# A change to a kernel

A Trainium2 kernel in raw Bass. Each change is traced through the code before it is run; then its result is given, and at the end why.

## The inputs

From the reference program:

~~~python
D_MODEL = 1024
BATCH = 1
SEQ = 1024
DEPTH = 1
N_META = 16
HEAD_DIM = 64
CONF_HEADS = 8
SC_HEADS = 8
CONF_W = CONF_HEADS * HEAD_DIM
SC_W = SC_HEADS * HEAD_DIM
MIX_W = CONF_W + SC_W
PROJ_W = 2 * CONF_W + 3 * SC_W
CONF_KERNEL = 31
SC_KERNEL = 3
N_GROUPS = 4
EXPERTS_PER_GROUP = 8
N_EXPERTS = N_GROUPS * EXPERTS_PER_GROUP
TOP_K_EXPERT = 2
D_EXPERT = 512
MOE_BLOCK = 256
EPS = 1e-6
kernel_name = "hymba_conformer_shortconv_hier_moe"
_drawn_inputs = setup_inputs
def setup_inputs(seed: int = 0) -> dict:
    key = jax.random.key(seed)
    ks = jax.random.split(key, 20)
    f32 = jnp.float32
    nrm = lambda k, shape, scale: jax.random.normal(k, shape, f32) * scale
    return {
        "x": nrm(ks[0], (BATCH, SEQ, D_MODEL), 1.0),
        "meta_tokens": nrm(ks[1], (N_META, D_MODEL), 1.0),
        "norm_mix_g": 1.0 + nrm(ks[2], (DEPTH, D_MODEL), 0.02),
        "w_in": nrm(ks[3], (DEPTH, D_MODEL, PROJ_W), D_MODEL ** -0.5),
        "conf_dw_w": nrm(ks[4], (DEPTH, CONF_KERNEL, CONF_W), CONF_KERNEL ** -0.5),
        "conf_dw_b": nrm(ks[5], (DEPTH, CONF_W), 0.02),
        "conf_ln_g": 1.0 + nrm(ks[6], (DEPTH, CONF_W), 0.02),
        "conf_ln_b": nrm(ks[7], (DEPTH, CONF_W), 0.02),
        "sc_conv_w": nrm(ks[8], (DEPTH, SC_KERNEL, SC_W), SC_KERNEL ** -0.5),
        "w_out": nrm(ks[9], (DEPTH, MIX_W, D_MODEL), MIX_W ** -0.5),
        "norm_ffn_g": 1.0 + nrm(ks[10], (DEPTH, D_MODEL), 0.02),
        "w_router_group": nrm(ks[11], (DEPTH, D_MODEL, N_GROUPS), D_MODEL ** -0.5),
        "b_router_group": nrm(ks[12], (DEPTH, N_GROUPS), 0.01),
        "w_router_expert": nrm(ks[13], (DEPTH, D_MODEL, N_EXPERTS), D_MODEL ** -0.5),
        "b_router_expert": nrm(ks[14], (DEPTH, N_EXPERTS), 0.01),
        "w_exp_gate": nrm(ks[15], (DEPTH, N_EXPERTS, D_MODEL, D_EXPERT), D_MODEL ** -0.5),
        "w_exp_up": nrm(ks[16], (DEPTH, N_EXPERTS, D_MODEL, D_EXPERT), D_MODEL ** -0.5),
        "w_exp_down": nrm(ks[17], (DEPTH, N_EXPERTS, D_EXPERT, D_MODEL), D_EXPERT ** -0.5),
        "final_norm_g": 1.0 + nrm(ks[18], (D_MODEL,), 0.02),
    }
def setup_inputs(seed=0):
    import zlib
    import numpy as np
    out = dict(_drawn_inputs(seed))
    spreads = {}
    factors = {'conf_ln_g': 3.148,
     'conf_ln_b': 3.46,
     'norm_ffn_g': 2.668,
     'b_router_group': 5.206,
     'b_router_expert': 5.513,
     'final_norm_g': 2.913}
    for name, (base, spread) in spreads.items():
        noise = np.random.default_rng([zlib.crc32(name.encode()), seed]).standard_normal(out[name].shape)
        drawn = base * np.exp(spread * noise) if base else spread * noise
        out[name] = __import__('jax').numpy.asarray(drawn.astype(out[name].dtype))
    for name, factor in factors.items():
        out[name] = (out[name] * factor).astype(out[name].dtype)
    return out
~~~

## The kernel

This version passes the check below. Parts that the changes do not touch are left out, as marked.

~~~python
import concourse.bass as bass
from concourse import mybir
from concourse.alu_op_type import AluOpType as ALU
ACT = mybir.ActivationFunctionType
AX = mybir.AxisListType
F32 = mybir.dt.float32
F32R = mybir.dt.float32r
I32 = mybir.dt.int32
U32 = mybir.dt.uint32
P = 128
D = 1024
KD = D // P
META = 16
SEQ = 1024
NT = SEQ // P
TG = META + SEQ
CW = 512
NJ = CW // P
TAPS, STAPS = 31, 3
HELP = 12
PAD = TAPS - 1 - META
ROLES = 5
GL, UU, CC, VV, BB = range(ROLES)
NX = 4
BLK = [(0, 348), (348, 346), (694, 346)]
NCH = TAPS + 3 + STAPS
CB, LG, LB, SW = TAPS, TAPS + 1, TAPS + 2, TAPS + 3
NG, NEG = 4, 8
NE = NG * NEG
NL = NG + NE
F = 512
KF = F // P
GUC, DNC = 8, 4
NC = GUC + DNC
AHEAD = DNC
RING = 6
MAXB = 2 * SEQ // P
MAX_LAST = NE + MAXB - 2
SLOTS = MAX_LAST + 4
EPS = 1e-6
OOB = 4096
class Tally:
    def __init__(self, eng, sem):
        self.eng, self.sem, self.n, self.term = eng, sem, 0, None
    def value(self):
        return self.n if self.term is None else self.term + self.n
    def step(self, ins):
        ins.then_inc(self.sem, 1)
        self.n += 1
        self.eng.wait_ge(self.sem, self.value())
    def loop(self, i, per, first=0):
        self.saved, self.per, self.first = self.n, per, first
        self.term = (i - first) * per if first else i * per
    def end(self, trips):
        assert self.n - self.saved == self.per, (self.n - self.saved, self.per)
        self.n = self.saved + self.per * trips
        self.term = None
def trunk(nc, x, meta, w_in, chan, g_mix, w_out, g_ffn, w_rt, b_rt, w_gate, w_up, w_down, g_fin, out):
    hn_rows = nc.dram_tensor("hn_rows", (SEQ, D), F32).ap()
    y_rows = nc.dram_tensor("y_rows", (2 * SEQ, D), F32).ap()
    R1, R2, R3, R4, ST, SM = 0, 66560, 107520, 140288, 157056, 206208
    base0 = (nc.sbuf_base + 31) // 32 * 32
    def at(name, shape, dt, offset):
        return nc.alloc_sbuf_tensor_at(name, shape, dt, offset=base0 + offset)
    class Bump:
        def __init__(self, start, end):
            self.o, self.end = start, end
        def __call__(self, name, shape, dt=F32):
            n = 4
            for s in shape[1:]:
                n *= s
            t = at(name, shape, dt, self.o)
            self.o += (n + 31) // 32 * 32
            assert self.o <= self.end, (name, self.o, self.end)
            return t
# ... lines 76 to 97 left out
    x_res = r("x_res", [P, 2, D])
    std = at("std", [P, 2, 512], F32, r.o)
    rstd = at("rstd", [P, 2, 512], F32, r.o + 4096)
    hn = r("hn", [P, 2, D])
    hn_t = r("hn_t", [P, KD, P])
    g_ffn_b = r("g_ffn_b", [P, D])
    r = Bump(R4, ST)
    tri = r("tri", [P, P])
    ones = r("ones", [P, P])
    tri_r = r("tri_r", [P, P], F32R)
    ones_r = r("ones_r", [P, P], F32R)
    iota_r = r("iota_r", [P, P])
    iota_s = r("iota_s", [P, SLOTS])
    part = r("part", [P, 1])
    rev = r("rev", [P, NEG])
    thr = r("thr", [P, 7, NE])
    asg_id = r("asg_id", [P, 2, NT])
    a1 = r("a1", [P, NT, NG, NEG])
    a2 = r("a2", [P, NT, NG, NEG])
    a12 = r("a12", [P, NT, NE], F32R)
    dest = r("dest", [P, NT, NE])
    prod = r("prod", [P, NT, NE])
    more = r("more", [P, 7, NE])
    b_sq = r("b_sq", [P, D])
    r = Bump(R2, R3)
    one_r = r("one_r", [P, 2 * NT, P], F32R)
    one_s = r("one_s", [P, 2 * NT, SLOTS])
    val_s = r("val_s", [P, 2 * NT, 3, SLOTS], F32R)
    g_sh = r("g_sh", [P, NT, NG])
    g_ex = r("g_ex", [P, NT, NG])
    g_one = r("g_one", [P, NT, NG])
    g_key = r("g_key", [P, NT, NG])
    sel = r("sel", [P, NT, NEG])
# ... lines 131 to 136 left out
    wk_hi = r("wk_hi", [P, 2, NT], F32R)
    wk_lo = r("wk_lo", [P, 2, NT], F32R)
    w_inv = r("w_inv", [P, SLOTS])
    dd = r("dd", [P, 2, NT])
    dd_i = r("dd_i", [P, 2, NT], I32)
    sl_i = r("sl_i", [P, 2, NT], I32)
    ro_i = r("ro_i", [P, 2, NT], I32)
    sl_f = r("sl_f", [P, 2, NT])
    ro_f = r("ro_f", [P, 2, NT])
    nblk = r("nblk", [P, NE])
    s_end = r("s_end", [P, NE])
    s_beg = r("s_beg", [P, NE])
    junk = r("junk", [P, NE])
    tab = r("tab", [P, 1])
    raw = at("raw", [P, ST // 4 + NC * D], F32, R1)
    ring = [at(f"ring{i}", [P, 2, D], F32R, R1 + NC * D * 4 + 8 * D * i if i < 2 else R2 + 8 * D * (i - 2)) for i in range(RING)]
    xt_hi = at("xt_hi", [P, KD, P], F32R, R2 + 8 * D * (RING - 2))
    xt_lo = at("xt_lo", [P, KD, P], F32R, R2 + 8 * D * (RING - 2) + D * 4)
    r = Bump(R4, ST)
    ht_hi = r("ht_hi", [P, KF, P], F32R)
# ... lines 157 to 163 left out
    f_sq = r("f_sq", [P, D])
    g_fin_b = at("g_fin_b", [P, D], F32, R2 + 8 * D * (RING - 2))
    stage = at("stage", [P, NC, D], F32, ST)
    tap_mul = [at(f"tap_mul{i}", [P, SEQ], F32, ST + (1 + i) * D * 4) for i in range(2)]
    tap_sum = at("tap_sum", [P, SEQ], F32, ST + 3 * D * 4)
    r = Bump(SM, SM + 6624)
    ident = r("ident", [P, P])
    ones_cw = r("ones_cw", [P, P])
    chan_sb = r("chan_sb", [P, NJ * NCH])
    logit = r("logit", [P, NT, NL])
    w_rt_sb = r("w_rt_sb", [P, KD, NL])
    b_rt_b = r("b_rt_b", [P, NL])
    stat = r("stat", [P, 3, 32])
    eps = r("eps", [P, 1])
    gidx = r("gidx", [P, SLOTS], I32)
    sidx = r("sidx", [P, SLOTS], I32)
    wgt = r("wgt", [P, SLOTS])
    gidx_cur = r("gidx_cur", [P, 1], I32)
    sidx_cur = r("sidx_cur", [P, 1], I32)
    slot_expert = r("slot_expert", [1, SLOTS], I32)
    slot_even = r("slot_even", [1, SLOTS], I32)
    expert_last = r("expert_last", [1, NE], I32)
    ps = nc.alloc_psum_tensor("ps", [P, 8, 512], F32)
    def sem(name):
        return nc.alloc_semaphore(name)
    param_in = [sem(f"param_in{i}") for i in range(5)]
    g2_in = sem("g2_in")
    g3_in = sem("g3_in")
# ... lines 192 to 195 left out
    hn_out = [sem(f"hn_out{i}") for i in range(2)]
# ... lines 197 to 227 left out
    ml_done = sem("ml_done")
    op_done = sem("op_done")
    h_done = sem("h_done")
    hroot = sem("hroot")
    hn_done = sem("hn_done")
    hturned = sem("hturned")
    hnt_done = sem("hnt_done")
    rt_done = sem("rt_done")
    lg_done = sem("lg_done")
    exp_in = sem("exp_in")
    exp_out = sem("exp_out")
    a_ready = sem("a_ready")
    ranks = sem("ranks")
    inv_in = sem("inv_in")
    inv_out = sem("inv_out")
    tab_in = sem("tab_in")
    tab_out = sem("tab_out")
    tables = sem("tables")
    part_h = sem("part_h")
    part_l = sem("part_l")
    used = sem("used")
    idx_ok = sem("idx_ok")
    xg_zero = sem("xg_zero")
    gathered = sem("gathered")
    xt_done = sem("xt_done")
    xt_h = sem("xt_h")
    xt_l = sem("xt_l")
    sil_done = sem("sil_done")
    hid_done = sem("hid_done")
    ht_done = sem("ht_done")
    ht_h = sem("ht_h")
# ... lines 259 to 266 left out
    EV_A, EV_D = 6, 9
    WO_SLOT = [5, 6, 7, 8, 9, 10, 11, 0]
    A0C, BC, FC = 0, 9, 17
    def bank(q, b):
        return ps[:, (3 * q + b) % 8, :]
    def rows(t):
        return mix[:, :, bass.ds(t * P, P)] if not isinstance(t, int) else mix[:, :, t * P:(t + 1) * P]
    def raw_chunk(even, c):
        if isinstance(even, int):
            o = even * (ST // 4) + c * D
            return raw[:, o:o + D]
        return raw[:, bass.ds(even * (ST // 4) + c * D, D)]
    def half(h):
        return slice(512 * h, 512 * h + 512)
    def quarter(q):
        return slice(256 * q, 256 * q + 256)
    def split8(ap):
        return ap.rearrange("p (k c) -> p k c", c=P)
# ... lines 285 to 287 left out
    def _(sp):
        sp.wait_ge(meta_zero, 1)
        sp.dma_start(x_in[0:META, 0, :], meta).then_inc(x_full[0], 16)
        sp.dma_start(g_mix_b[:], g_mix.partition_broadcast(P)).then_inc(param_in[0], 16)
        for n in range(1, NX):
            sp.dma_start(x_in[:, n, :], x[(n - 1) * P:n * P, :]).then_inc(x_full[n], 16)
        sp.dma_start(stage[:, GL, :], w_in[GL]).then_inc(wi_full[GL], 16)
        for n in range(NX, NT + 1):
            if n == NT:
                sp.dma_start(stage[:, UU, :], w_in[UU]).then_inc(wi_full[UU], 16)
            sp.wait_ge(scaled, n - NX + 1)
            sp.dma_start(x_in[:, n % NX, :], x[(n - 1) * P:n * P, :]).then_inc(x_full[n % NX], 16)
        sp.dma_start(chan_sb[:], chan).then_inc(param_in[1], 16)
        for q in (CC, VV, BB):
            sp.dma_start(stage[:, q, :], w_in[q]).then_inc(wi_full[q], 16)
        for k in range(KD - 1):
            sp.dma_start(stage[:, WO_SLOT[k], :], w_out[k * P:(k + 1) * P, :]).then_inc(wo_full[k], 16)
        sp.dma_start(w_rt_sb[:], w_rt.rearrange("(k p) n -> p k n", p=P)).then_inc(param_in[2], 16)
        sp.dma_start(b_rt_b[:], b_rt.partition_broadcast(P)).then_inc(param_in[3], 16)
        with sp.Fori(0, NJ - 1) as j:
            for q in range(ROLES):
                sp.wait_ge(wi_l, ROLES * j + q + 1)
                sp.dma_start(stage[:, q, :], w_in[bass.ds(ROLES * j + ROLES + q, 1)].rearrange("a p n -> (a p) n")).then_inc(wi_full[q], 16)
        sp.wait_ge(wi_l, ROLES * NJ)
        sp.dma_start(stage[:, WO_SLOT[7], :], w_out[7 * P:8 * P, :]).then_inc(wo_full[7], 16)
        sp.wait_ge(proj, NJ * ROLES * 3)
        sp.dma_start(g_ffn_b[:], g_ffn.partition_broadcast(P)).then_inc(g2_in, 16)
        for t in range(2):
            sp.dma_start(x_res[:, t, :], x[t * P:(t + 1) * P, :]).then_inc(xr_full[t], 16)
        def load_chunk(e, c, even):
            if c < GUC:
                src, k, q = (w_up if c % 2 else w_gate), KD, c // 2
            else:
                src, k, q = w_down, KF, c - GUC
            if isinstance(e, int):
                ap = src[e].rearrange("(p k) f -> p (k f)", k=k)
            else:
                ap = src[bass.ds(e, 1)].rearrange("a (p k) f -> (a p) (k f)", k=k)
            if not isinstance(e, int) or e:
                sp.wait_ge(st_full[c], e * 16)
            sp.dma_start(raw_chunk(even, c), ap[:, q * D:(q + 1) * D]).then_inc(st_full[c], 16)
# ... lines 329 to 332 left out
        with sp.Fori(0, 3) as i:
            for par in range(2):
                sp.wait_ge(hn_done, 2 * i + par + 1)
                sp.dma_start(hn_rows[bass.ds((2 * i + par) * P, P), :], hn[:, par, :]).then_inc(hn_out[par], 16)
                sp.dma_start(x_res[:, par, :], x[bass.ds((2 * i + par + 2) * P, P), :]).then_inc(xr_full[par], 16)
        for t in (6, 7):
            sp.wait_ge(hn_done, t + 1)
            sp.dma_start(hn_rows[t * P:(t + 1) * P, :], hn[:, t % 2, :]).then_inc(hn_out[t % 2], 16)
        sp.wait_ge(op_done, NT)
        for c in range(NC):
            load_chunk(1, c, 0)
        sp.wait_ge(tables, 1)
        def last_slot(e):
            return sp.value_load(expert_last[0:1, bass.ds(e, 1)] if not isinstance(e, int) else expert_last[0:1, e:e + 1],
                                 min_val=0, max_val=MAX_LAST)
        def load_gate_up(e, even):
            slot = last_slot(e - 2)
            for c in range(GUC):
                sp.wait_ge(part_l, slot * NC + c + 1)
                load_chunk(e, c, even)
        def load_down(e, even):
            slot = last_slot(e - 2)
            for c in range(GUC, NC):
                sp.wait_ge(part_l, slot * NC + NC + c + 1)
                load_chunk(e, c, even)
# ... lines 358 to 366 left out
        last = sp.value_load(expert_last[0:1, NE - 1:NE], min_val=NE - 1, max_val=MAX_LAST)
        sp.wait_ge(xt_l, last + 2)
        sp.wait_ge(used, last * NC + GUC - DNC)
        sp.dma_start(g_fin_b[:], g_fin.partition_broadcast(P)).then_inc(g3_in, 16)
        sp.wait_ge(y_out, last * 16 + 16)
        for t in range(NT):
            for k in range(2):
                sp.dma_start(ys[:, t, k, :], y_rows[k * SEQ + t * P:k * SEQ + (t + 1) * P, :]).then_inc(ys_full[t], 16)
        for t in range(NT):
            sp.wait_ge(o_done, t + 1)
# ... lines 377 to 380 left out
    def _(pool):
# ... lines 382 to 386 left out
        nc.gpsimd.memset(ones_cw[:], 1.0 / CW).then_inc(consts, 1)
        def wi_low(q, count):
            pool.wait_ge(wi_h, count)
            nc.gpsimd.tensor_tensor(wi_lo[:, q, :], stage[:, q, :], wi_hi[:, q, :].bitcast(F32), ALU.subtract).then_inc(wi_l, 1)
        with pool.Fori(0, NJ) as j:
            for q in range(ROLES):
                wi_low(q, ROLES * j + q + 1)
        for i in range(1, HELP):
            pool.wait_ge(tap_ready, i + 1)
            if i > 1:
                pool.wait_ge(tap_added, i - 1)
            nc.gpsimd.tensor_tensor(tap_sum[:], tap_sum[:], tap_mul[i % 2][:], ALU.add).then_inc(tap_added, 1)
        for k in range(KD):
            pool.wait_ge(wo_h, k + 1)
            nc.gpsimd.tensor_tensor(wo_lo[:, k, :], stage[:, WO_SLOT[k], :], wo_hi[:, k, :].bitcast(F32),
                                    ALU.subtract).then_inc(wo_l, 1)
        pool.wait_ge(var_done, 2)
        own.step(nc.gpsimd.memset(ones[:], 1.0))
        own.step(nc.gpsimd.memset(tri[:], 1.0))
        own.step(nc.gpsimd.affine_select(out=tri[:], in_=tri[:], compare_op=ALU.is_gt, fill=0.0, base=0,
                                         pattern=[[1, P]], channel_multiplier=-1))
        nc.gpsimd.tensor_copy(ones_r[:], ones[:]).then_inc(rconsts, 1)
        nc.gpsimd.tensor_copy(tri_r[:], tri[:]).then_inc(rconsts, 1)
        for ap, pattern, base, cm in (
                (iota_r[:], [[1, P]], 0, 0), (iota_s[:], [[1, SLOTS]], 0, 0), (part[:], [[0, 1]], 0, 1),
                (rev[:], [[-1, NEG]], NEG, 0), (thr[:], [[P, 7], [0, NE]], P, 0),
                (asg_id[:], [[SEQ, 2], [P, NT]], -OOB, 1)):
            nc.gpsimd.iota(ap, pattern=pattern, base=base, channel_multiplier=cm,
                           allow_small_or_imprecise_dtypes=True).then_inc(rconsts, 1)
        for h in range(2):
            pool.wait_ge(hn_out[h], 16 * NT // 2)
        pool.wait_ge(inv_in, 10)
        nc.gpsimd.memset(x_g[:], 0.0).then_inc(xg_zero, 1)
        pool.wait_ge(tables, 1)
        last = pool.value_load(expert_last[0:1, NE - 1:NE], min_val=NE - 1, max_val=MAX_LAST)
        pool.wait_ge(xg_zero, 1)
        def column(table, g):
            return table[:, g:g + 1] if isinstance(g, int) else table[:, bass.ds(g, 1)]
        def gather(g, copies):
            if not isinstance(g, int) or g:
                pool.wait_ge(xt_done, g)
            nc.gpsimd.tensor_copy(gidx_cur[:], column(gidx, g)).then_inc(idx_ok, 1)
            pool.wait_ge(idx_ok, copies)
            nc.gpsimd.indirect_dma_start(out=x_g[:], out_offset=None, in_=hn_rows,
                                         in_offset=bass.IndirectOffsetOnAxis(ap=gidx_cur[:, 0:1].bitcast(U32), axis=0),
                                         bounds_check=g + SEQ - 1, oob_is_err=False).then_inc(gathered, 16)
        def scatter(g, copies):
            if not isinstance(g, int) or g:
                pool.wait_ge(y_out, g * 16)
            nc.gpsimd.tensor_copy(sidx_cur[:], column(sidx, g)).then_inc(idx_ok, 1)
            pool.wait_ge(idx_ok, copies)
            pool.wait_ge(y_ev, g + 1)
            nc.gpsimd.indirect_dma_start(out=y_rows,
                                         out_offset=bass.IndirectOffsetOnAxis(ap=sidx_cur[:, 0:1].bitcast(U32), axis=0),
                                         in_=y_sb[:], in_offset=None,
                                         bounds_check=g + 2 * SEQ - 1, oob_is_err=False).then_inc(y_out, 16)
        for g in range(3):
            gather(g, g + 1)
        gather(3, 4)
        scatter(0, 5)
        with pool.Fori(1, MAX_LAST + 1) as i:
            with pool.If(i < last):
                gather(i + 3, 2 * i + 4)
                scatter(i, 2 * i + 5)
            with pool.Else():
                with pool.If(i < last + 1):
                    scatter(i, 2 * i + 4)
    @block.scalar
    def _(act):
        own = Tally(act, act_own)
        act.wait_ge(eps_ok, 1)
        def mean_root(src, junk_out, column, done):
            ssq = stat[:, 0, bass.ds(column, 1)] if not isinstance(column, int) else stat[:, 0, column:column + 1]
            rt = stat[:, 1, bass.ds(column, 1)] if not isinstance(column, int) else stat[:, 1, column:column + 1]
            own.step(nc.scalar.activation(junk_out, src, ACT.Square, accum_out=ssq))
            nc.scalar.activation(rt, ssq, ACT.Sqrt, bias=eps[:], scale=1.0 / D).then_inc(done, 1)
        def a0_root(n, buf, full):
            act.wait_ge(x_full[buf], full)
            mean_root(x_in[:, buf, :], x_sq[:], n, root)
        def a0_hi(n, par, t0, w):
            act.wait_ge(turned, n + 1)
            for b in range(2):
                o = xn_hi[:, 4 * b:4 * b + 4, t0:t0 + w] if isinstance(t0, int) else xn_hi[:, 4 * b:4 * b + 4, bass.ds(t0, w)]
                ins = nc.scalar.copy(o, split8(ps[:, 4 + 2 * par + b, :])[:, :, 0:w])
            ins.then_inc(xh_done, 1)
        def wi_split(q, full):
            act.wait_ge(wi_full[q], full)
            nc.scalar.copy(wi_hi[:, q, :], stage[:, q, :]).then_inc(wi_h, 1)
        a0_root(0, 0, 16)
        a0_root(1, 1, 16)
        a0_hi(0, 0, 0, META)
        for n in range(2, NT + 1):
            a0_root(n, n % NX, 16 * (n // NX + 1))
            a0_hi(n - 1, (n - 1) % 2, (n - 2) * P + META, P)
            if n in (3, 7):
                wi_split(GL if n == 3 else UU, 16)
        a0_hi(NT, NT % 2, (NT - 1) * P + META, P)
        for q in (CC, VV, BB):
            wi_split(q, 16)
        def helpers(first, end):
            for i in range(first, end):
                k = TAPS - HELP + i
                if i >= 3:
                    act.wait_ge(tap_added, i - 2)
                nc.scalar.activation(tap_mul[i % 2][:] if i else tap_sum[:], a_buf[:, k:k + SEQ], ACT.Copy,
                                     scale=chan_sb[:, (NJ - 1) * NCH + k:(NJ - 1) * NCH + k + 1]).then_inc(tap_ready, 1)
        def body_a(j, split_next):
            for b, (t0, n) in enumerate(BLK):
                act.wait_ge(proj, 15 * j + b + 1)
                nc.scalar.activation(sig[:, t0:t0 + n], bank(GL, b)[:, 0:n], ACT.Sigmoid).then_inc(ev_act, 1)
            if not split_next:
                act.wait_ge(ev_dve, EV_D * NJ + 3)
                act.wait_ge(wi_l, ROLES * NJ - 1)
                helpers(0, 5)
            if split_next:
                wi_split(GL, 16 * j + 32)
                act.wait_ge(proj, 15 * j + 6)
                wi_split(UU, 16 * j + 32)
# ... lines 505 to 519 left out
        for k in range(KD):
            act.wait_ge(wo_full[k], 16)
            nc.scalar.copy(wo_hi[:, k, :], stage[:, WO_SLOT[k], :]).then_inc(wo_h, 1)
        def m_split(t, par):
            if not isinstance(t, int) or t >= 2:
                act.wait_ge(op_done, t - 1)
            nc.scalar.copy(m_hi[:, par], rows(t)).then_inc(mh_done, 1)
        def squares(h):
            for j in range(NJ):
                act.wait_ge(cent_done, h * NJ + j + 1)
                nc.scalar.activation(sq[:, h, j, :], mix[:, j, half(h)], ACT.Square).then_inc(sq_done, 1)
        def deviation(h):
            act.wait_ge(var_done, h + 1)
            nc.scalar.activation(std[:, h, :], ps[:, 6 + h, :], ACT.Sqrt, bias=eps[:]).then_inc(std_done, 1)
        def ln_silu(q):
            act.wait_ge(nrm_done, q + 1)
            for j in range(NJ):
                c = j * NCH
                ins = nc.scalar.activation(mix[:, j, quarter(q)], mix[:, j, quarter(q)], ACT.Silu,
                                           bias=chan_sb[:, c + LB:c + LB + 1], scale=chan_sb[:, c + LG:c + LG + 1])
            ins.then_inc(silu_done, 1)
            act.wait_ge(silu_done, q + 1)
# ... lines 542 to 551 left out
        def b_root(t):
            act.wait_ge(h_done, t + 1)
            mean_root(rows(t), split8(b_sq[:]), t + BC, hroot)
        def hnt_copy(t):
            act.wait_ge(hturned, t + 1)
            for b in range(2):
                ins = nc.scalar.copy(hn_t[:, 4 * b:4 * b + 4, :], split8(ps[:, 4 + b, :]))
            ins.then_inc(hnt_done, 1)
# ... lines 560 to 574 left out
        def split(n, place, c, e, even):
            if not isinstance(n, int) or n >= RING:
                act.wait_ge(used, n - RING + 1)
            act.wait_ge(st_full[c], e * 16 + 16)
            nc.scalar.copy(ring[place % RING][:, 0, :], raw_chunk(even, c)).then_inc(part_h, 1)
        def xt_copy(count):
            act.wait_ge(xt_done, count)
            for b in range(2):
                ins = nc.scalar.copy(xt_hi[:, 4 * b:4 * b + 4, :], ps[:, 4 + b, :].rearrange("p (k c) -> p k c", c=P))
            ins.then_inc(xt_h, 1)
        def ht_copy(s):
            act.wait_ge(ht_done, s + 1)
            nc.scalar.copy(ht_hi[:], ps[:, 6, :].rearrange("p (k c) -> p k c", c=P)).then_inc(ht_h, 1)
        def y_copy(s, count, copies):
            act.wait_ge(used, count)
            act.wait_ge(idx_ok, copies)
            for n in range(2):
                ins = nc.scalar.activation(y_sb[:, 512 * n:512 * n + 512], ps[:, 2 + n, :], ACT.Copy,
                                           scale=wgt[:, bass.ds(s, 1)])
            ins.then_inc(y_ev, 1)
        act.wait_ge(op_done, NT)
        split(0, 0, 0, 0, 1)
        split(1, 1, 1, 0, 1)
        act.wait_ge(tables, 1)
        last = act.value_load(expert_last[0:1, NE - 1:NE], min_val=NE - 1, max_val=MAX_LAST)
        def expert_of(g):
            e, even = (t[0:1, bass.ds(g, 1)] if not isinstance(g, int) else t[0:1, g:g + 1] for t in (slot_expert, slot_even))
            return act.value_load(e, min_val=0, max_val=NE - 1), act.value_load(even, min_val=0, max_val=1)
# ... lines 603 to 608 left out
        after = expert_of(1)
# ... lines 610 to 643 left out
    def _(dve):
# ... lines 645 to 649 left out
        def a0_scale(n):
            dve.wait_ge(root, n + 1)
            own.step(v.reciprocal(stat[:, 2, n:n + 1], stat[:, 1, n:n + 1]))
            v.scalar_tensor_tensor(out=x_sc[:, n % 2, :], in0=x_in[:, n % NX, :], scalar=stat[:, 2, n:n + 1], in1=g_mix_b[:],
                                   op0=ALU.mult, op1=ALU.mult).then_inc(scaled, 1)
        def a0_lo(n, t0, w):
            dve.wait_ge(xh_done, n + 1)
            for b in range(2):
                hi, lo = (a[:, 4 * b:4 * b + 4, t0:t0 + w] for a in (xn_hi, xn_lo))
                ins = v.tensor_tensor(lo, split8(ps[:, 4 + 2 * (n % 2) + b, :])[:, :, 0:w], hi.bitcast(F32), ALU.subtract)
            ins.then_inc(xl_done, 1)
        dve.wait_ge(param_in[0], 16)
        a0_scale(0)
        a0_scale(1)
# ... lines 664 to 667 left out
        a0_lo(NT, (NT - 1) * P + META, P)
        dve.wait_ge(param_in[1], 16)
        def body_a(j, first, second, end):
            def const(k):
                return chan_sb[:, bass.ds(j * NCH + k, 1)] if not isinstance(j, int) else chan_sb[:, j * NCH + k:j * NCH + k + 1]
            def line(off):
                if isinstance(j, int):
                    return mix[:, off + j, :]
                return mix[:, bass.ds(j + off, 1), :].rearrange("p a t -> p (a t)")
# ... lines 677 to 724 left out
        dve.wait_ge(tap_added, HELP - 1)
        v.tensor_tensor(mix[:, NJ - 1, :], mix[:, NJ - 1, :], tap_sum[:], ALU.add).then_inc(conv_done, 1)
        dve.wait_ge(conv_done, NJ)
        def center(h):
            dve.wait_ge(mean_done, h + 1)
            for j in range(NJ):
                v.tensor_tensor(mix[:, j, half(h)], mix[:, j, half(h)], ps[:, 4 + h, :], ALU.subtract).then_inc(cent_done, 1)
        def normalise(q):
            h, part_ = q // 2, slice(256 * (q % 2), 256 * (q % 2) + 256)
            dve.wait_ge(std_done, h + 1)
            own.step(v.reciprocal(rstd[:, h, part_], std[:, h, part_]))
            dve.wait_ge(sq_done, NJ * (h + 1))
            for j in range(NJ):
                ins = v.tensor_tensor(mix[:, j, quarter(q)], mix[:, j, quarter(q)], rstd[:, h, part_], ALU.mult)
            ins.then_inc(nrm_done, 1)
            dve.wait_ge(nrm_done, q + 1)
# ... lines 741 to 743 left out
        normalise(1)
        def m_low(t, par):
            dve.wait_ge(mh_done, t + 1)
            v.tensor_tensor(m_lo[:, par], rows(t), m_hi[:, par].bitcast(F32), ALU.subtract).then_inc(ml_done, 1)
        def h_rows(t, par, full):
            dve.wait_ge(xr_full[par], full)
            dve.wait_ge(op_done, t + 1)
            hs = rows(t)
            for b in range(2):
                ins = v.tensor_tensor(hs[:, 4 * b:4 * b + 4, :], split8(ps[:, 2 * par + b, :]),
                                      split8(x_res[:, par, 512 * b:512 * b + 512]), ALU.add)
            ins.then_inc(h_done, 1)
        def hn_rows_of(t, par, stored):
            col = (lambda k: stat[:, k, bass.ds(t + BC, 1)]) if not isinstance(t, int) else (lambda k: stat[:, k, BC + t:BC + t + 1])
            dve.wait_ge(hroot, t + 1)
            if stored is not None:
                dve.wait_ge(hn_out[par], stored)
            own.step(v.reciprocal(col(2), col(1)))
            v.scalar_tensor_tensor(out=hn[:, par, :], in0=rows(t), scalar=col(2), in1=g_ffn_b[:],
                                   op0=ALU.mult, op1=ALU.mult).then_inc(hn_done, 1)
        def logits(t, par):
            dve.wait_ge(rt_done, t + 1)
            o = logit[:, bass.ds(t, 1), :].rearrange("p a n -> p (a n)") if not isinstance(t, int) else logit[:, t, :]
            v.tensor_tensor(o, ps[:, 6 + par, 0:NL], b_rt_b[:], ALU.add).then_inc(lg_done, 1)
        dve.wait_ge(g2_in, 16)
        dve.wait_ge(param_in[3], 16)
        m_low(0, 0)
        m_low(1, 1)
        normalise(2)
        normalise(3)
        h_rows(0, 0, 16)
        hn_rows_of(0, 0, None)
        m_low(2, 0)
        h_rows(1, 1, 16)
        hn_rows_of(1, 1, None)
        m_low(3, 1)
        logits(0, 0)
# ... lines 781 to 786 left out
                logits(2 * i + 1 + k, 1 - k)
                h_rows(2 * i + 3 + k, 1 - k, 16 * i + 32 + 16 * k)
                hn_rows_of(2 * i + 3 + k, 1 - k, 16 * i + 16 + 16 * k)
            own.end(2)
        logits(5, 1)
        h_rows(7, 1, 64)
        hn_rows_of(7, 1, 48)
        logits(6, 0)
        logits(7, 1)
        dve.wait_ge(lg_done, NT)
        dve.wait_ge(rconsts, 8)
        step = own.step
        lg_g = logit[:, :, 0:NG]
        lg_e = logit[:, :, NG:NL].rearrange("p t (g e) -> p t g e", g=NG)
        def spread(ap, n):
            return ap.unsqueeze(2).broadcast_to([P, ap.shape[1], n])
        def over_tiles(ap, n=NT):
            return ap.unsqueeze(1).broadcast_to([P, n, ap.shape[1]])
        m_g, m_1, m_2, k_m, diff, q_e, g_sum, g_top, den, r_den = (vec[:, k, :] for k in range(10))
        step(v.tensor_reduce(m_g, lg_g, AX.X, ALU.max))
        v.tensor_tensor(g_sh[:], lg_g, spread(m_g, NG), ALU.subtract).then_inc(exp_in, 1)
        def first_max(src, top, n, keybuf, onehot):
            step(v.tensor_tensor(keybuf, src, spread(top, n), ALU.is_equal))
            step(v.tensor_tensor(keybuf, keybuf, over_tiles(rev[:, NEG - n:NEG]), ALU.mult))
            step(v.tensor_reduce(k_m, keybuf, AX.X, ALU.max))
            step(v.tensor_tensor(onehot, keybuf, spread(k_m, n), ALU.is_equal))
        first_max(lg_g, m_g, NG, g_key[:], g_one[:])
        one4 = g_one[:].unsqueeze(3).broadcast_to([P, NT, NG, NEG])
        step(v.tensor_tensor(a1[:], lg_e, one4, ALU.mult))
        step(v.tensor_reduce(sel[:], a1[:].rearrange("p t g e -> p t e g"), AX.X, ALU.add))
        step(v.tensor_reduce(m_1, sel[:], AX.X, ALU.max))
        first_max(sel[:], m_1, NEG, key[:], o1[:])
        step(v.scalar_tensor_tensor(out=sel2[:], in0=o1[:], scalar=-3.0e38, in1=sel[:], op0=ALU.mult, op1=ALU.add))
        step(v.tensor_reduce(m_2, sel2[:], AX.X, ALU.max))
        v.tensor_tensor(diff, m_2, m_1, ALU.subtract).then_inc(exp_in, 1)
        first_max(sel2[:], m_2, NEG, key[:], o2[:])
        for a, o in ((a1, o1), (a2, o2)):
            step(v.tensor_tensor(a[:], o[:].unsqueeze(2).broadcast_to([P, NT, NG, NEG]), one4, ALU.mult))
        flat1, flat2 = (a[:].rearrange("p t g e -> p t (g e)") for a in (a1, a2))
        v.tensor_tensor(a12[:], flat1, flat2, ALU.add).then_inc(a_ready, 1)
        dve.wait_ge(exp_out, 2)
        step(v.tensor_reduce(g_sum, g_ex[:], AX.X, ALU.add))
        step(v.reciprocal(g_top, g_sum))
        step(v.tensor_scalar(den, q_e, 1.0, None, ALU.add))
        step(v.reciprocal(r_den, den))
        step(v.tensor_tensor(wk[:, 0, :], g_top, r_den, ALU.mult))
        step(v.tensor_tensor(wk[:, 1, :], wk[:, 0, :], q_e, ALU.mult))
        step(v.tensor_copy(wk_hi[:], wk[:]))
        step(v.tensor_tensor(wk_lo[:], wk[:], wk_hi[:].bitcast(F32), ALU.subtract))
        dve.wait_ge(ranks, 1)
        step(v.tensor_tensor(more[:], over_tiles(ps[:, 6, 0:NE], 7), thr[:], ALU.is_gt))
        step(v.tensor_reduce(nblk[:], more[:].rearrange("p b e -> p e b"), AX.X, ALU.add))
        step(v.tensor_scalar(nblk[:], nblk[:], 1.0, None, ALU.add))
        step(v.tensor_tensor_scan(s_end[:], ones[:, 0:NE], nblk[:], 0.0, ALU.mult, ALU.add))
        step(v.tensor_tensor(s_beg[:], s_end[:], nblk[:], ALU.subtract))
        step(v.scalar_tensor_tensor(out=dest[:], in0=over_tiles(s_beg[:]), scalar=float(P),
                                    in1=ps[:, 7, 0:NT * NE].rearrange("p (t e) -> p t e", e=NE), op0=ALU.mult, op1=ALU.add))
        for k, a in enumerate((flat1, flat2)):
            step(v.tensor_tensor(prod[:], dest[:], a, ALU.mult))
            step(v.tensor_reduce(dd[:, k, :], prod[:], AX.X, ALU.add))
        step(v.tensor_copy(dd_i[:], dd[:]))
        step(v.tensor_scalar(sl_i[:], dd_i[:], 7, None, ALU.arith_shift_right))
        step(v.tensor_scalar(ro_i[:], dd_i[:], P - 1, None, ALU.bitwise_and))
        step(v.tensor_copy(sl_f[:], sl_i[:]))
        step(v.tensor_copy(ro_f[:], ro_i[:]))
        for k in range(2):
            a = slice(k * NT, k * NT + NT)
            v.tensor_tensor(one_r[:, a, :], over_tiles(iota_r[:]), spread(ro_f[:, k, :], P), ALU.is_equal).then_inc(inv_in, 1)
            v.tensor_tensor(one_s[:, a, :], over_tiles(iota_s[:]), spread(sl_f[:, k, :], SLOTS), ALU.is_equal).then_inc(inv_in, 1)
            dve.wait_ge(inv_in, 5 * k + 2)
            for i, value in enumerate((asg_id[:], wk_hi[:].bitcast(F32), wk_lo[:].bitcast(F32))):
                v.tensor_tensor(val_s[:, a, i, :], one_s[:, a, :], spread(value[:, k, :], SLOTS), ALU.mult).then_inc(inv_in, 1)
        step(v.tensor_scalar(junk[:], s_end[:], part[:], 0.0, ALU.is_le, ALU.add, accum_out=tab[:, 0:1]))
        v.tensor_scalar(tab[:, 0:1], tab[:, 0:1], float(NE - 1), None, ALU.min).then_inc(tab_in, 1)
        step(v.tensor_scalar(expert_last[:], s_end[0:1, :], -1.0, None, ALU.add))
        dve.wait_ge(inv_out, 1)
        step(v.tensor_scalar(sidx[:], ps[:, 6, 0:SLOTS], float(OOB), None, ALU.add))
        step(v.tensor_scalar(gidx[:], sidx[:], OOB + SEQ - 1, None, ALU.bitwise_and))
        step(v.tensor_copy(w_inv[:], ps[:, 6, SLOTS:2 * SLOTS]))
        step(v.tensor_tensor(wgt[:], ps[:, 6, 2 * SLOTS:3 * SLOTS], w_inv[:], ALU.add))
        dve.wait_ge(tab_out, 1)
        step(v.tensor_copy(slot_expert[:], ps[0:1, 5, 0:SLOTS]))
        v.tensor_scalar(slot_even[:], slot_expert[:], 1, 1, ALU.bitwise_and, ALU.bitwise_xor).then_inc(tables, 1)
        def low(n, place, c, even, inc=1):
            dve.wait_ge(part_h, n + 1)
            r_ = ring[place % RING]
            v.tensor_tensor(r_[:, 1, :], raw_chunk(even, c), r_[:, 0, :].bitcast(F32), ALU.subtract).then_inc(part_l, inc)
        def xt_low(count):
            dve.wait_ge(xt_h, count)
            for b in range(2):
                ins = v.tensor_tensor(xt_lo[:, 4 * b:4 * b + 4, :], split8(ps[:, 4 + b, :]),
                                      xt_hi[:, 4 * b:4 * b + 4, :].bitcast(F32), ALU.subtract)
            ins.then_inc(xt_l, 1)
        def ht_low(s):
            dve.wait_ge(ht_h, s + 1)
            v.tensor_tensor(ht_lo[:], split8(ps[:, 6, :]), ht_hi[:].bitcast(F32), ALU.subtract).then_inc(ht_l, 1)
        dve.wait_ge(tables, 1)
        last = dve.value_load(expert_last[0:1, NE - 1:NE], min_val=NE - 1, max_val=MAX_LAST)
        def even_of(g):
            return dve.value_load(slot_even[0:1, bass.ds(g, 1)], min_val=0, max_val=1)
        def hidden(g):
            dve.wait_ge(sil_done, g + 1)
            v.tensor_tensor(hid[:], ps[:, 1, :], sil[:], ALU.mult).then_inc(hid_done, 1)
# ... lines 890 to 914 left out
        def f_out(t):
            dve.wait_ge(froot, t + 1)
            step(v.reciprocal(stat[:, 2, FC + t:FC + t + 1], stat[:, 1, FC + t:FC + t + 1]))
            v.scalar_tensor_tensor(out=ys[:, t, 1, :], in0=ys[:, t, 0, :], scalar=stat[:, 2, FC + t:FC + t + 1],
                                   in1=g_fin_b[:], op0=ALU.mult, op1=ALU.mult).then_inc(o_done, 1)
        dve.wait_ge(g3_in, 16)
        for t in range(NT):
            dve.wait_ge(ys_full[t], 32)
            step(v.tensor_tensor(split8(ys[:, t, 0, :]), rows(t), split8(ys[:, t, 0, :]), ALU.add))
            v.tensor_tensor(ys[:, t, 0, :], ys[:, t, 0, :], ys[:, t, 1, :], ALU.add).then_inc(z_done, 1)
            if t >= 1:
                dve.wait_ge(z_done, t + 1)
# ... lines 927 to 929 left out
    def _(pe):
        mm = nc.tensor.matmul
        def three(o, s_hi, s_lo, m_hi_, m_lo_, start, stop):
            mm(o, s_hi, m_hi_, start=start, stop=False)
            mm(o, s_hi, m_lo_, start=False, stop=False)
            return mm(o, s_lo, m_hi_, start=False, stop=stop)
        pe.wait_ge(consts, 2)
        def turn(src, banks, step_k):
            for k in range(KD):
                ins = nc.tensor.transpose(ps[:, banks + k // 4, (k % 4) * P:(k % 4 + 1) * P],
                                          src[:, k:D:KD] if step_k else src[:, k * P:(k + 1) * P], ident[:])
            return ins
        def a0_turn(n, half):
            pe.wait_ge(scaled, n + 1)
            if not isinstance(n, int) or n >= 2:
                pe.wait_ge(xl_done, n - 1)
            turn(x_sc[:, half, :], 4 + 2 * half, False).then_inc(turned, 1)
        def taken(j, n):
            q, b = n % 15 // 3, n % 3
            turn_ = j + 1 if n >= 0 else j
            if q in (GL, CC):
                pe.wait_ge(ev_act, EV_A * turn_ + (3 if q == CC else 0) + b + 1)
            else:
                pe.wait_ge(ev_dve, EV_D * turn_ + {UU: 0, VV: 3, BB: 6}[q] + b + 1)
        def project(j, q, b, ks=range(KD)):
            t0, n = BLK[b]
# ... lines 956 to 967 left out
        EARLY = {5: (0, range(0, 4)), 6: (0, range(4, 8)), 7: (1, range(0, 4)), 8: (1, range(4, 8))}
# ... lines 969 to 992 left out
        for h in range(2):
            for j in range(NJ):
                pe.wait_ge(sq_done, h * NJ + j + 1)
                ins = mm(ps[:, 6 + h, :], ones_cw[:], sq[:, h, j, :], start=j == 0, stop=j == NJ - 1)
            ins.then_inc(var_done, 1)
        def out_proj(t, par):
            pe.wait_ge(ml_done, t + 1)
            if not isinstance(t, int) or t >= 2:
                pe.wait_ge(h_done, t - 1)
            for b in range(2):
                for k in range(KD):
                    ins = three(ps[:, 2 * par + b, :], m_hi[:, par, k, :], m_lo[:, par, k, :],
                                wo_hi[:, k, 512 * b:512 * b + 512], wo_lo[:, k, 512 * b:512 * b + 512], k == 0, k == KD - 1)
            ins.then_inc(op_done, 1)
        def turn_h(t, par):
            pe.wait_ge(hn_done, t + 1)
            if not isinstance(t, int) or t >= 1:
                pe.wait_ge(hnt_done, t)
            turn(hn[:, par, :], 4, False).then_inc(hturned, 1)
        def router(t, par):
            pe.wait_ge(hnt_done, t + 1)
            for k in range(KD):
                ins = mm(ps[:, 6 + par, 0:NL], hn_t[:, k, :], w_rt_sb[:, k, :], start=k == 0, stop=k == KD - 1)
            ins.then_inc(rt_done, 1)
        pe.wait_ge(wo_l, KD)
        pe.wait_ge(param_in[2], 16)
        out_proj(0, 0)
        out_proj(1, 1)
        turn_h(0, 0)
        with pe.Fori(0, 3) as i:
            for k in range(2):
                out_proj(2 * i + 2 + k, k)
                router(2 * i + k, k)
                turn_h(2 * i + 1 + k, 1 - k)
        router(6, 0)
        turn_h(7, 1)
        router(7, 1)
        pe.wait_ge(rconsts, 8)
        pe.wait_ge(a_ready, 1)
        for t in range(NT):
            mm(ps[:, 6, 0:NE], ones_r[:], a12[:, t, :], start=t == 0, stop=t == NT - 1)
        mm(ps[:, 7, 0:NT * NE], tri_r[:], a12[:].rearrange("p t e -> p (t e)"), start=True, stop=False)
        for t in range(NT - 1):
            ins = mm(ps[:, 7, (t + 1) * NE:NT * NE].rearrange("p (t e) -> p t e", e=NE), ones_r[:],
                     a12[:, t, :].unsqueeze(1).broadcast_to([P, NT - 1 - t, NE]), start=False, stop=t == NT - 2)
        ins.then_inc(ranks, 1)
        for a in range(2 * NT):
            if a % NT == 0:
                pe.wait_ge(inv_in, 5 * (a // NT) + 5)
            ins = mm(ps[:, 6, 0:3 * SLOTS], one_r[:, a, :], val_s[:, a].rearrange("p k s -> p (k s)"),
                     start=a == 0, stop=a == 2 * NT - 1)
        ins.then_inc(inv_out, 1)
        pe.wait_ge(tab_in, 1)
        mm(ps[0:1, 5, 0:P], tab[:], ident[:], start=True, stop=True).then_inc(tab_out, 1)
        def turn_x(count):
            pe.wait_ge(gathered, count * 16)
            turn(x_g[:], 4, True).then_inc(xt_done, 1)
        def turn_hid(s):
            pe.wait_ge(hid_done, s + 1)
            for k in range(KF):
                ins = nc.tensor.transpose(ps[:, 6, k * P:(k + 1) * P], hid[:, k:F:KF], ident[:])
            ins.then_inc(ht_done, 1)
        def gate_up(g, place, middle):
# ... lines 1056 to 1058 left out
            for c in range(GUC):
# ... lines 1060 to 1067 left out
                if c == 3 and middle is not None:
                    turn_hid(middle)
        def down(s, count, place):
            pe.wait_ge(ht_l, s + 1)
            for c in range(DNC):
                pe.wait_ge(part_l, count + c + 1)
                r_ = ring[(place + c) % RING]
                for n in range(2):
                    cols = slice(512 * n, 512 * n + 512)
                    ins = three(ps[:, 2 + n, :], ht_hi[:, c, :], ht_lo[:, c, :], r_[:, 0, cols], r_[:, 1, cols],
                                c == 0, c == DNC - 1)
                ins.then_inc(used, 1)
        pe.wait_ge(tables, 1)
        last = pe.value_load(expert_last[0:1, NE - 1:NE], min_val=NE - 1, max_val=MAX_LAST)
        turn_x(1)
# ... lines 1083 to 1095 left out
def kernel(x, meta_tokens, norm_mix_g, w_in, conf_dw_w, conf_dw_b, conf_ln_g, conf_ln_b, sc_conv_w, w_out, norm_ffn_g,
# ... lines 1097 to 1117 left out
    args = [nc.dram_tensor(f"in_{k}", v.shape, mybir.dt.from_np(v.dtype), kind="ExternalInput").ap()
            for k, v in arrays.items()]
    args.append(nc.dram_tensor("out_0", (SEQ, D), F32, kind="ExternalOutput").ap())
# ... lines 1121 to 1124 left out
~~~

## The check

Each version is built for the chip and then run in the instruction-level simulator with its race detector on. The run must end, and the outputs must be finite and agree with the reference within bounds. A version can fail by a data race, a semaphore race, a deadlock, NaN or inf, wrong values, a read of memory that it has not written, or a refusal by the build. The simulator fills memory that was never written with NaN and refuses most reads of bytes that still belong to an earlier tile. The race detector takes semaphore waits and drains, with what follows from them, as order. Queue order serves between TensorE's matmuls and transposes, except in the row-tile case below; on another engine it does not order a compute instruction's write after an earlier compute instruction's read, whatever the distance. It also counts as data races, when nothing orders them, two engines on one PSUM bank and 32-partition quadrant, reads included; two matmuls from different row tiles of one tiling mode into one bank and quadrant; and two Pool instructions in which different Q7 cores both read or both write the same 16 partitions, the cores being counted from each operand's start partition. A wait on an engine's compute instruction covers its earlier compute instructions. Most reads of SBUF or PSUM bytes last written under another tensor's name are refused, padding included.

## Change 1, to the kernel above

~~~diff
--- before.py
+++ after.py
@@ -112,13 +112,14 @@
     rev = r("rev", [P, NEG])
     thr = r("thr", [P, 7, NE])
     asg_id = r("asg_id", [P, 2, NT])
+    b_sq = at("b_sq", [P, D], F32, r.o)
     a1 = r("a1", [P, NT, NG, NEG])
     a2 = r("a2", [P, NT, NG, NEG])
     a12 = r("a12", [P, NT, NE], F32R)
     dest = r("dest", [P, NT, NE])
     prod = r("prod", [P, NT, NE])
     more = r("more", [P, 7, NE])
-    b_sq = r("b_sq", [P, D])
+    logit_t = r("logit_t", [NL, SEQ])
     r = Bump(R2, R3)
     one_r = r("one_r", [P, 2 * NT, P], F32R)
     one_s = r("one_s", [P, 2 * NT, SLOTS])
@@ -143,6 +144,7 @@
     ro_i = r("ro_i", [P, 2, NT], I32)
     sl_f = r("sl_f", [P, 2, NT])
     ro_f = r("ro_f", [P, 2, NT])
+    count = r("count", [P, NE])
     nblk = r("nblk", [P, NE])
     s_end = r("s_end", [P, NE])
     s_beg = r("s_beg", [P, NE])
@@ -172,7 +174,7 @@
     chan_sb = r("chan_sb", [P, NJ * NCH])
     logit = r("logit", [P, NT, NL])
     w_rt_sb = r("w_rt_sb", [P, KD, NL])
-    b_rt_b = r("b_rt_b", [P, NL])
+    b_rt_c = r("b_rt_c", [NL, 1])
     stat = r("stat", [P, 3, 32])
     eps = r("eps", [P, 1])
     gidx = r("gidx", [P, SLOTS], I32)
@@ -234,6 +236,7 @@
     hnt_done = sem("hnt_done")
     rt_done = sem("rt_done")
     lg_done = sem("lg_done")
+    lg_turned = sem("lg_turned")
     exp_in = sem("exp_in")
     exp_out = sem("exp_out")
     a_ready = sem("a_ready")
@@ -246,6 +249,7 @@
     part_h = sem("part_h")
     part_l = sem("part_l")
     used = sem("used")
+    gidx_ready = sem("gidx_ready")
     idx_ok = sem("idx_ok")
     xg_zero = sem("xg_zero")
     gathered = sem("gathered")
@@ -303,7 +307,7 @@
         for k in range(KD - 1):
             sp.dma_start(stage[:, WO_SLOT[k], :], w_out[k * P:(k + 1) * P, :]).then_inc(wo_full[k], 16)
         sp.dma_start(w_rt_sb[:], w_rt.rearrange("(k p) n -> p k n", p=P)).then_inc(param_in[2], 16)
-        sp.dma_start(b_rt_b[:], b_rt.partition_broadcast(P)).then_inc(param_in[3], 16)
+        sp.dma_start(b_rt_c[:], b_rt.rearrange("(n a) -> n a", a=1)).then_inc(param_in[3], 16)
         with sp.Fori(0, NJ - 1) as j:
             for q in range(ROLES):
                 sp.wait_ge(wi_l, ROLES * j + q + 1)
@@ -417,8 +421,7 @@
             pool.wait_ge(hn_out[h], 16 * NT // 2)
         pool.wait_ge(inv_in, 10)
         nc.gpsimd.memset(x_g[:], 0.0).then_inc(xg_zero, 1)
-        pool.wait_ge(tables, 1)
-        last = pool.value_load(expert_last[0:1, NE - 1:NE], min_val=NE - 1, max_val=MAX_LAST)
+        pool.wait_ge(gidx_ready, 1)
         pool.wait_ge(xg_zero, 1)
         def column(table, g):
             return table[:, g:g + 1] if isinstance(g, int) else table[:, bass.ds(g, 1)]
@@ -442,6 +445,8 @@
                                          bounds_check=g + 2 * SEQ - 1, oob_is_err=False).then_inc(y_out, 16)
         for g in range(3):
             gather(g, g + 1)
+        pool.wait_ge(tables, 1)
+        last = pool.value_load(expert_last[0:1, NE - 1:NE], min_val=NE - 1, max_val=MAX_LAST)
         gather(3, 4)
         scatter(0, 5)
         with pool.Fori(1, MAX_LAST + 1) as i:
@@ -478,8 +483,9 @@
         for n in range(2, NT + 1):
             a0_root(n, n % NX, 16 * (n // NX + 1))
             a0_hi(n - 1, (n - 1) % 2, (n - 2) * P + META, P)
-            if n in (3, 7):
-                wi_split(GL if n == 3 else UU, 16)
+            if n == 3:
+                wi_split(GL, 16)
+        wi_split(UU, 16)
         a0_hi(NT, NT % 2, (NT - 1) * P + META, P)
         for q in (CC, VV, BB):
             wi_split(q, 16)
@@ -763,8 +769,8 @@
                                    op0=ALU.mult, op1=ALU.mult).then_inc(hn_done, 1)
         def logits(t, par):
             dve.wait_ge(rt_done, t + 1)
-            o = logit[:, bass.ds(t, 1), :].rearrange("p a n -> p (a n)") if not isinstance(t, int) else logit[:, t, :]
-            v.tensor_tensor(o, ps[:, 6 + par, 0:NL], b_rt_b[:], ALU.add).then_inc(lg_done, 1)
+            o = logit_t[:, bass.ds(t * P, P)] if not isinstance(t, int) else logit_t[:, t * P:(t + 1) * P]
+            v.tensor_scalar(o, ps[0:NL, 6 + par, 0:P], b_rt_c[:], None, ALU.add).then_inc(lg_done, 1)
         dve.wait_ge(g2_in, 16)
         dve.wait_ge(param_in[3], 16)
         m_low(0, 0)
@@ -793,9 +799,10 @@
         hn_rows_of(7, 1, 48)
         logits(6, 0)
         logits(7, 1)
-        dve.wait_ge(lg_done, NT)
         dve.wait_ge(rconsts, 8)
         step = own.step
+        dve.wait_ge(lg_turned, 1)
+        step(v.tensor_copy(logit[:], ps[:, 6, P:P + NT * NL].rearrange("p (t n) -> p t n", n=NL)))
         lg_g = logit[:, :, 0:NG]
         lg_e = logit[:, :, NG:NL].rearrange("p t (g e) -> p t g e", g=NG)
         def spread(ap, n):
@@ -834,11 +841,13 @@
         step(v.tensor_copy(wk_hi[:], wk[:]))
         step(v.tensor_tensor(wk_lo[:], wk[:], wk_hi[:].bitcast(F32), ALU.subtract))
         dve.wait_ge(ranks, 1)
-        step(v.tensor_tensor(more[:], over_tiles(ps[:, 6, 0:NE], 7), thr[:], ALU.is_gt))
+        step(v.tensor_reduce(count[:], ps[:, 6, 0:NT * NE].rearrange("p (t e) -> p e t", e=NE), AX.X, ALU.add))
+        step(v.tensor_tensor(more[:], over_tiles(count[:], 7), thr[:], ALU.is_gt))
         step(v.tensor_reduce(nblk[:], more[:].rearrange("p b e -> p e b"), AX.X, ALU.add))
         step(v.tensor_scalar(nblk[:], nblk[:], 1.0, None, ALU.add))
         step(v.tensor_tensor_scan(s_end[:], ones[:, 0:NE], nblk[:], 0.0, ALU.mult, ALU.add))
         step(v.tensor_tensor(s_beg[:], s_end[:], nblk[:], ALU.subtract))
+        dve.wait_ge(ranks, 2)
         step(v.scalar_tensor_tensor(out=dest[:], in0=over_tiles(s_beg[:]), scalar=float(P),
                                     in1=ps[:, 7, 0:NT * NE].rearrange("p (t e) -> p t e", e=NE), op0=ALU.mult, op1=ALU.add))
         for k, a in enumerate((flat1, flat2)):
@@ -856,12 +865,14 @@
             dve.wait_ge(inv_in, 5 * k + 2)
             for i, value in enumerate((asg_id[:], wk_hi[:].bitcast(F32), wk_lo[:].bitcast(F32))):
                 v.tensor_tensor(val_s[:, a, i, :], one_s[:, a, :], spread(value[:, k, :], SLOTS), ALU.mult).then_inc(inv_in, 1)
+        for h in range(2):
+            dve.wait_ge(hn_out[h], 16 * NT // 2)
         step(v.tensor_scalar(junk[:], s_end[:], part[:], 0.0, ALU.is_le, ALU.add, accum_out=tab[:, 0:1]))
         v.tensor_scalar(tab[:, 0:1], tab[:, 0:1], float(NE - 1), None, ALU.min).then_inc(tab_in, 1)
         step(v.tensor_scalar(expert_last[:], s_end[0:1, :], -1.0, None, ALU.add))
         dve.wait_ge(inv_out, 1)
         step(v.tensor_scalar(sidx[:], ps[:, 6, 0:SLOTS], float(OOB), None, ALU.add))
-        step(v.tensor_scalar(gidx[:], sidx[:], OOB + SEQ - 1, None, ALU.bitwise_and))
+        v.tensor_scalar(gidx[:], sidx[:], OOB + SEQ - 1, None, ALU.bitwise_and).then_inc(gidx_ready, 1)
         step(v.tensor_copy(w_inv[:], ps[:, 6, SLOTS:2 * SLOTS]))
         step(v.tensor_tensor(wgt[:], ps[:, 6, 2 * SLOTS:3 * SLOTS], w_inv[:], ALU.add))
         dve.wait_ge(tab_out, 1)
@@ -1012,7 +1023,7 @@
         def router(t, par):
             pe.wait_ge(hnt_done, t + 1)
             for k in range(KD):
-                ins = mm(ps[:, 6 + par, 0:NL], hn_t[:, k, :], w_rt_sb[:, k, :], start=k == 0, stop=k == KD - 1)
+                ins = mm(ps[0:NL, 6 + par, 0:P], w_rt_sb[:, k, :], hn_t[:, k, :], start=k == 0, stop=k == KD - 1)
             ins.then_inc(rt_done, 1)
         pe.wait_ge(wo_l, KD)
         pe.wait_ge(param_in[2], 16)
@@ -1026,11 +1037,16 @@
                 turn_h(2 * i + 1 + k, 1 - k)
         router(6, 0)
         turn_h(7, 1)
+        def turn_logits(t):
+            pe.wait_ge(lg_done, t + 1)
+            return nc.tensor.transpose(ps[:, 6, P + t * NL:P + t * NL + NL], logit_t[:, t * P:(t + 1) * P], ident[0:NL, 0:NL])
+        for t in range(NT - 1):
+            turn_logits(t)
         router(7, 1)
+        turn_logits(NT - 1).then_inc(lg_turned, 1)
         pe.wait_ge(rconsts, 8)
         pe.wait_ge(a_ready, 1)
-        for t in range(NT):
-            mm(ps[:, 6, 0:NE], ones_r[:], a12[:, t, :], start=t == 0, stop=t == NT - 1)
+        mm(ps[:, 6, 0:NT * NE], ones_r[:], a12[:].rearrange("p t e -> p (t e)"), start=True, stop=True).then_inc(ranks, 1)
         mm(ps[:, 7, 0:NT * NE], tri_r[:], a12[:].rearrange("p t e -> p (t e)"), start=True, stop=False)
         for t in range(NT - 1):
             ins = mm(ps[:, 7, (t + 1) * NE:NT * NE].rearrange("p (t e) -> p t e", e=NE), ones_r[:],
~~~

### Trace

1. Hunks in order.
- R4: `b_sq` now aliases the bytes from `a1` onward; new `logit_t` [36,1024] takes its old place.
- R2: new `count` [P,32].
- SM: `b_rt_b` becomes `b_rt_c` [36,1].
- New semaphores `lg_turned`, `gidx_ready`.
- SP: bias DMA into `b_rt_c`, on `param_in[3]`.
- Pool: gathers 0..2 wait `gidx_ready`; the `tables` wait and the `last` load move after them.
- ACT: `wi_split(UU)` moves from n=7 to after the loop.
- DVE `logits`: reads `ps[0:36, 6+par, 0:128]`, writes `logit_t`.
- DVE: `lg_done` wait replaced by `lg_turned`, then a copy from bank 6 to `logit`.
- DVE: `count` reduce from bank 6; `ranks` waits 1 and 2.
- DVE: added `hn_out` waits; `gidx` increments `gidx_ready` instead of `step`.
- PE: router operands swapped; `turn_logits` into bank 6; counts in one matmul incrementing `ranks`.

2. Space. `logit_t` is 4096 bytes per partition, the same as the old `b_sq`, so R4 is unchanged. R2 holds 40960. `one_r` 8192, `one_s` 16·50·4 = 3200, `val_s` 9600, together 20992; the other printed tiles are a few KiB, the tiles of lines 131 to 136 are left out, and growth is 128 bytes. SM shrinks from 160 to 32 for the bias. No overflow is visible.

3. `b_sq` alias. It covers `a1`, `a2`, `a12`, `dest`, 1024 bytes each. Is ACT's last write ordered before DVE's first `a1` write? ACT writes `b_sq` in `mean_root` under `own.step`, then increments `hroot`. `hn_rows_of(7, 1, 48)` waits `hroot >= 8` before `step(v.tensor_tensor(a1[:], ...))`. `b_sq` is only a junk output. `a1`, `a2`, `a12`, `dest` are each written in full under their own names before any read. That wait closes it.

4. Router operands. Stationary `w_rt_sb[:, k, :]` is [128,36], moving `hn_t[:, k, :]` is [128,128], output [36,128] fp32 from partition 0, 512 bytes in one bank. It covers quadrants 0 and 1. `tensor_scalar` has one PSUM input and the [36,1] fp32 pointer `b_rt_c`, all at partition 0; `dve.wait_ge(param_in[3], 16)` precedes it. The bias DMA moves one element per partition, which is element-sized descriptors but only 36.

5. Router against `logits` bank reuse. `router(t)` writes bank 6+t%2, last read by `logits(t-2)`. DVE order: `logits(0)`, `hn_rows_of(2)` (in the left-out lines 781 to 786 for the even tile), and in the printed tail `logits(5,1)`, `h_rows(7)`, `hn_rows_of(7)`. `turn_h(7,1)` waits `hn_done >= 8`, which covers `logits(5)`, and `router(7,1)` follows on PE. For `router(6,0)`: `turn_h(6)` waits `hn_done >= 7`; the printed loop line puts `logits(2i+1+k)` before `hn_rows_of(2i+3+k)`, so `logits(4)` (i=1,k=1) precedes `hn_rows_of(6)`. Ordered by `hn_done`.

6. `turn_logits` and bank 6. Outputs are columns 128+36t to 164+36t: t=0 at 128..164, t=7 at 380..416, below 512. All 128 partitions are written, so quadrants 0 and 1 are included. The Trainium skill, PSUM — Partial Sum Buffer, states that two engines collide in one bank and quadrant even at disjoint columns. Who reads bank 6 at that time? `logits(6, 0)` reads `ps[0:36, 6, 0:128]` after `rt_done >= 7`.
- PE order: `router(6,0)` (raises `rt_done` to 7), `turn_h(7,1)` (waits `hn_done >= 8`, `hnt_done >= 7`), then `turn_logits(0)` with `lg_done >= 1`.
- DVE order: `logits(5,1)`, `h_rows(7)`, `hn_rows_of(7,1,48)` (raises `hn_done` to 8), then `logits(6,0)`.
- So `hn_done >= 8` covers DVE up to `hn_rows_of(7)`, where `lg_done` is 6. `logits(6,0)` comes after that increment.
- `turn_logits(0..5)` wait `lg_done >= 1..6`, all already met. Only `turn_logits(6)` waits `lg_done >= 7`.
- Reverse direction: `logits(6,0)` waits only `rt_done >= 7`, which precedes those transposes on PE.
Six PE writes to bank 6, quadrants 0 and 1, have no order with the DVE read of bank 6 in either direction. Both start just after `hn_done` reaches 8. This is a PSUM bank conflict, present on every schedule as a missing order.

7. The rest of that block. `turn_logits(6)` and `(7)` wait `lg_done >= 7, 8`, covering the `logit_t` writes. `logits(7,1)` reads bank 7, which no transpose touches. The transposes use K=36 rows from partition 0 with `ident[0:NL, 0:NL]`, the same row start as every other matmul, so no second row tile writes the bank. The DVE copy waits `lg_turned >= 1`, raised by the last transpose; matmuls complete in program order (the Trainium skill, TensorE: Matmul & The Clock Gate). The removed `lg_done >= NT` wait is implied through `turn_logits(7)`.

8. `ranks`. The count matmul writes bank 6 columns 0..256 after `a_ready`, which follows the stepped `logit` copy. `ranks` goes 1 there and 2 after the bank 7 group. The `count` reduce reads bank 6 after `ranks >= 1` while PE writes bank 7, a different bank. `dest` waits `ranks >= 2`. The next bank 6 write waits `inv_in >= 5`, raised after the stepped reduce. Values: the sum over t of per-tile column sums equals the old accumulated count.

9. `gidx_ready`. Pool's `gather(0..2)` read `gidx` after `gidx_ready >= 1`. `gather(1)` waits `xt_done >= 1`, from `turn_x(1)` after PE's `tables` wait; `tables` comes from DVE and needs nothing from Pool's gathers, so no cycle. `scatter(0)` and `last` still follow `tables`. The dropped `step` removes one `own` increment and its count together. `gidx` reads `sidx`, which is stepped. `x_g` keeps `xg_zero` and the `hn_out` waits.

10. DVE `hn_out[h] >= 64`. Four stores per parity at 16 each give 64. The last stores wait `hn_done >= 7, 8`, already raised, and SP issues them before its `tables` wait. The waits are met.

11. `wi_split(UU)`. The order GL, UU, CC, VV, BB of `wi_h` is kept, so Pool's counts hold. SP issues the UU DMA at n=8 before the `scaled` wait, so `wi_full[UU]` reaches 16. The projections on PE that consume it are in left-out lines and are not judged here.

12. Weighing. No build refusal, deadlock or semaphore fault shows in the printed lines. The one fault found is step 6: `turn_logits(0..5)` writing bank 6 unordered against `logits(6, 0)` reading bank 6 in quadrants 0 and 1. It is met before the later routing code. The forecast is a failure by data race, a PSUM bank conflict.

Verdict before the run: it fails with a data race (chance of passing: 6 in 100).

### Result

The version failed with a data race.

~~~text
PsumBankConflict: PSUM bank conflict (core 0): PE WRITE(ps) and the earlier DVE READ(ps) both use PSUM bank 6, partitions 0-31, and nothing orders them: the earlier instruction is DVE instruction #275 and engine PE is only synchronized with DVE instructions through #274.
Prior Instruction I-2620 : DVE TensorScalarPtr wait:S[rt_done]>=7 out=[dt.float32@logit_t_90_set+768:[[1024, 36], [1, 128]]] in=[dt.float32@ps_set+3072:[[4096, 36], [1, 128]], dt.float32@b_rt_c_147_set:[[1, 36], [1, 1]]] op0=AluOpType.add reverse0=False op1=AluOpType.bypass reverse1=False apply_transpose=False is_tensor_scalar_addr=False is_scalar_tensor_tensor=False is_tensor_tensor_scan=False negate_second_output=False  update:S[lg_done]++1
Current Instruction I-4287 :  PE Matmult wait:S[lg_done]>=1 out=[dt.float32@ps_set+3200:[[4096, 128], [1, 36]]] in=[dt.float32@ident_142_set:[[128, 36], [1, 36]], dt.float32@logit_t_90_set:[[1024, 36], [1, 128]]] start_tensor_calc=True stop_tensor_calc=True is_transpose=True tile_size=(64, 128) tile_position=(0, 0) 
~~~

## Trying a fix

Step 6 of the trace found this fault. I-4287, waiting `lg_done` >= 1, is `turn_logits(0)`; DVE #275, I-2620, waiting `rt_done` >= 7, is `logits(6, 0)`. Both use bank 6, and PE knows DVE only through #274. A wait for seven logit tiles must precede the first transpose.

~~~diff
--- before.py
+++ after.py
@@ -1041,4 +1041,5 @@
             pe.wait_ge(lg_done, t + 1)
             return nc.tensor.transpose(ps[:, 6, P + t * NL:P + t * NL + NL], logit_t[:, t * P:(t + 1) * P], ident[0:NL, 0:NL])
+        pe.wait_ge(lg_done, NT - 1)
         for t in range(NT - 1):
             turn_logits(t)
~~~

With `lg_done` >= 7, every transpose follows DVE's bank 6 read in `logits(6, 0)`. That read needs only `rt_done` >= 7, already issued by `router(6, 0)`, so no cycle arises. `logits(7, 1)` reads bank 7, leaving the last transpose clear. No space or count changes. The remaining risk is a later fault in the routing, early gathers or aliased R4 bytes that this conflict hid; the printed orders there hold. Chance of passing: 87 in 100.

The patched version passed the check.

The run confirms that the one added wait removes the conflict; the patched version was not run on a chip. It cures the fault. The try's "must precede the first transpose" is too strong: bank 2 would also serve for the transposes and the copy (not run), since its last reader, `h_rows(7, 1, 64)`, is covered by `hn_done >= 8`. The patch gives up any overlap of `turn_logits(0)` to `(5)` with `logits(6, 0)`.

## Why change 1 failed

The rule comes from the Trainium skill, PSUM — Partial Sum Buffer: two engines that access one bank and 32-partition quadrant at the same time collide, at disjoint columns too. The original kernel also read bank 6 in `logits(6, 0)`, but PE's next write there followed `pe.wait_ge(a_ready, 1)`.

A chip is exposed too (not run): no wait keeps the two apart, although PE first runs the eight transposes of `turn_h(7, 1)` after `hn_done` reaches 8, and the skill page reports `PSUM_COLLISION` and mostly wrong read data on overlap.

The trace in hindsight. Step 6 decided it. Its remark that both start just after `hn_done` reaches 8 is loose: PE first runs the eight transposes of `turn_h(7, 1)`, and `logits(6, 0)` waits on `rt_done`, not on `hn_done`. The missing order does not depend on it.

Step 7 says the transposes have "the same row start as every other matmul". The matmul lines of `project` and `gate_up` are left out, so "every other" was unchecked. It holds for the printed matmuls.

Steps 2, 5 and 11 rested partly on left-out lines: the R2 tiles, `hn_rows_of(2)` with the head of the DVE loop, and the projections on PE. The patched version adds only one wait, so in the simulator the space total, the router bank reuse, the `b_sq` alias, `gidx_ready`, `ranks` and the moved `wi_split(UU, 16)` pass as they stand in the change. The trace named no second fault, and the run showed none.

To carry over. When a change puts new writes into spare columns of a PSUM bank that another engine also uses, list every access of that engine to the bank and quadrant, and check that each is ordered before or after each new write. A per-tile wait like `lg_done >= t + 1` covers DVE only through tile t, not a later tile's read of the bank.
